# A change to a kernel

A Trainium2 kernel in raw Bass. Each change is traced through the code before it is run; then its result is given, and at the end why.

## The inputs

From the reference program:

~~~python
D_MODEL = 1024
BATCH = 1
SEQ = 256
DEPTH = 2
HEAD_DIM = 64
MIX_WIDTH = D_MODEL
N_HEADS_A = (MIX_WIDTH // 2) // (2 * HEAD_DIM)
DV_A = 2 * HEAD_DIM
N_HEADS_B = (MIX_WIDTH // 2) // HEAD_DIM
DILATED_PATTERNS = ((128, 1), (512, 4), (2048, 16))
N_HEADS_C = (MIX_WIDTH // 2) // HEAD_DIM
MOBA_BLOCK = 256
MOBA_TOPK = 3
MOBA_Q_CHUNK = 16
N_HEADS_D = (MIX_WIDTH // 2) // HEAD_DIM
FORGET_BIAS_INIT = 4.0
Q_BLOCK = 128
NUM_BUCKETS = 32
MAX_DISTANCE = 128
N_BIAS_HEADS = max(N_HEADS_A + N_HEADS_B, N_HEADS_C)
D_FF = -(-8 * D_MODEL // (3 * 256)) * 256
LN_EPS = 1e-5
DEEPNORM_ALPHA = (2 * DEPTH) ** 0.25
DEEPNORM_BETA = (8 * DEPTH) ** -0.25
ATTN_SCALE = HEAD_DIM ** -0.5
AB_SIZES = [N_HEADS_A * 2 * HEAD_DIM, N_HEADS_A * 2 * HEAD_DIM, N_HEADS_A * DV_A,
            N_HEADS_B * HEAD_DIM, N_HEADS_B * HEAD_DIM, N_HEADS_B * HEAD_DIM]
CD_SIZES = [N_HEADS_C * HEAD_DIM] * 3 + [N_HEADS_D * HEAD_DIM] * 3 + [N_HEADS_D]
IN_AB = sum(AB_SIZES)
NA_KH = 8
def setup_inputs(seed=0):
    out = dict(first_inputs(seed))
    for name, value in second_inputs(seed + 1).items():
        if name != "x":
            out[name + "_2"] = value
    return out
def setup_inputs(seed=0):
    import zlib
    import numpy as np
    out = dict(_drawn_inputs(seed))
    spreads = {}
    factors = {'b_ada': 3.955,
     'diff_subln_g': 8.0,
     'forget_b': 32.056,
     'b_ada_2': 2.797,
     'norm_g_2': 8.0,
     'qk_norm_g_2': 8.0,
     'na_rpb_2': 8.0,
     'wa_sink_2': 8.0}
    for name, (base, spread) in spreads.items():
        noise = np.random.default_rng([zlib.crc32(name.encode()), seed]).standard_normal(out[name].shape)
        drawn = base * np.exp(spread * noise) if base else spread * noise
        out[name] = jnp.asarray(drawn.astype(out[name].dtype))
    for name, factor in factors.items():
        out[name] = (out[name] * factor).astype(out[name].dtype)
    return out
~~~

## The kernel

This version passes the check below. Parts that the changes do not touch are left out, as marked.

~~~python
from contextlib import ExitStack
import numpy as np
import concourse.bass as bass
from concourse import mybir
F32 = mybir.dt.float32
F32R = mybir.dt.float32r
ALU = mybir.AluOpType
ACT = mybir.ActivationFunctionType
AX = mybir.AxisListType
P = 128
D = 1024
NT = D // P
T = 256
DFF = 2816
NF = DFF // P
DEPTH = 2
HD = 64
CW = 256
KC = 8
PIECE = 2
SPLIT = 4
RAW = 4
ALPHA = (2 * DEPTH) ** 0.25
LN_EPS, NORM_EPS = 1e-5, 1e-6
SCALE = HD ** -0.5
LAMBDA_INIT = 0.8 - 0.6
NA_H = 8
RPB_H, RPB_W = 15, 31
NEG = -1e30
BIAS_L = 384
AW = 512
AK = KC * CW // AW
AG = KC // AK
N_T5 = 20
NA_ROWS, NA_WIDTH = 7, 128
NA_LINE = 2 * NA_H * NA_ROWS * NA_WIDTH
# ... lines 37 to 83 left out
    def __init__(self, sem, credit=0):
        self.sem, self.total, self.credit = sem, credit, credit
    def take(self, n):
        at = self.total
        self.total += n
        return at
class At:
    def __init__(self, reg, u, unroll, n):
        self.reg, self.u, self.unroll, self.n = reg, u, unroll, n
    def __call__(self, f):
        first = f(self.u)
        if self.reg is None:
            return first
        steps = [f(self.u + self.unroll * k) for k in range(self.n)]
        by = steps[1] - steps[0]
        assert all(b - a == by for a, b in zip(steps, steps[1:])), steps
        return self.reg * by + first if by else first
def each(eng, lo, hi, unroll, body, chain=None, links=0):
    for s in range(lo, hi):
        body(At(None, s, 1, 1))
class Chain:
    def __init__(self, eng, sem):
        self.eng, self.sem, self.k, self.reg, self.per = eng, sem, 0, None, 0
    def enter(self, reg, per):
        self.reg, self.per, self.start = reg, per, self.k
    def leave(self, n):
        assert self.k - self.start == self.per, (self.k - self.start, self.per)
        self.k, self.reg = self.start + n * self.per, None
    def mark(self, ins):
        self.k += 1
        ins.then_inc(self.sem, 1)
        return self.k
    def wait(self, k):
        self.eng.wait_ge(self.sem, self.reg * self.per + k if self.reg is not None else k)
    def link(self, ins):
        self.wait(self.mark(ins))
class Chunk:
    def __init__(self, n, kind, weight, k0, kt, c0, cw, order):
        self.n, self.kind, self.weight = n, kind, weight
        self.k0, self.kt, self.c0, self.cw, self.order = k0, kt, c0, cw, order
        self.pieces = []
class Piece:
    def __init__(self, g, chunk, k0, kt):
        self.g, self.chunk, self.k0, self.kt = g, chunk, k0, kt
class Stage:
    def __init__(self, kind, *, ada=None, bias=None, bias_in=None, chunks=None, diff=None,
                 first=None, gain=None, gain_b=None, gate=None, groups=None, h_wait=None, half=None, hidden=None,
                 hi=None, host=None, items=None, koff=None, ktile=None, last_ln=None, layer=None, hosted=None,
                 mm=None, n=None, name=None, nblk=None, need=None, normed=None, o_wait=None, out=None, pairs=None,
                 q_in=None, qoff=None, qtile=None, ready=None, rmm=None, ro=None, root=None, rows=None, sums=None, scale=None,
                 shift=None, silu=None, sink=None, sq=None, steps=None, take=None, unroll=None, vblk=None,
# ... lines 135 to 139 left out
        self.last_ln, self.layer, self.hosted, self.mm, self.n = last_ln, layer, hosted, mm, n
        self.name, self.nblk, self.need, self.normed, self.o_wait, self.out = name, nblk, need, normed, o_wait, out
        self.pairs, self.q_in, self.qoff, self.qtile, self.ready = pairs, q_in, qoff, qtile, ready
        self.rmm, self.ro, self.root, self.rows, self.sums, self.scale = rmm, ro, root, rows, sums, scale
        self.shift, self.silu, self.sink, self.sq, self.steps = shift, silu, sink, sq, steps
        self.take, self.unroll, self.vblk, self.vcol, self.vrow = take, unroll, vblk, vcol, vrow
        self.vw, self.what, self.x, self.x_out, self.a32 = vw, what, x, x_out, a32
        self.halves, self.sub = halves, sub
class Group:
    def __init__(self, n, tally, done):
        self.n, self.tally, self.done = n, tally, done
class Item:
    def __init__(self, what, chunk, grp, host, n):
        self.what, self.chunk, self.grp, self.host, self.n = what, chunk, grp, host, n
class Rows:
    def __init__(self, chunks, host, grp):
        self.chunks, self.host, self.grp = chunks, host, grp
class Half:
    def __init__(self, n, p, qt, nb, q, k, qoff, koff, vblk, vcol, vw, vrow, bias, sink, diff, out):
        self.n, self.p, self.qt, self.nb, self.q, self.k = n, p, qt, nb, q, k
        self.qoff, self.koff, self.vblk, self.vcol, self.vw, self.vrow = qoff, koff, vblk, vcol, vw, vrow
        self.bias, self.sink, self.diff, self.out = bias, sink, diff, out
        self.units = 1 if diff else 2
        self.slots = 2 if nb == 4 else 1
class Step:
    def __init__(self, g, u, host, gg, ug):
        self.g, self.u, self.host, self.gg, self.ug = g, u, host, gg, ug
def build(nc, a, c, out):
    ctx = ExitStack()
    with ctx:
        _build(nc, ctx, a, c, out)
def _build(nc, ctx, a, c, out):
    def sem(name):
        return ctx.enter_context(nc.semaphore(name))
    def sb(name, shape, dt=F32):
        return ctx.enter_context(nc.sbuf_tensor(name, shape, dt))
    X = sb("X", [P, NT, 2 * T])
    HH = sb("H_hi", [P, NT, 2 * T], F32R)
    HL = sb("H_lo", [P, NT, 2 * T], F32R)
    RAWS = sb("raw_weights", [P, RAW, KC * CW])
    WH = sb("weight_hi", [P, SPLIT, PIECE * CW], F32R)
    WL = sb("weight_lo", [P, SPLIT, PIECE * CW], F32R)
    T1 = sb("tmp1", [P, 2, 2 * T])
    T2 = sb("tmp2", [P, 2, 2 * T])
    RB = sb("rstd", [P, 2 * T])
    ident = sb("ident", [P, P])
    ones = sb("ones", [P, P])
    head_cols = sb("head_cols", [P, 50])
    rotate = sb("rotate", [P, P])
    SILU_C = sb("silu_c", [P, 24])
    C_COLS = sb("c_cols", [P, 24])
    B1 = sb("b_ada_cols", [P, 2, 48])
    B2 = sb("b_ada2_cols", [P, 2, 72])
    G_COLS = sb("gain_cols", [P, 112])
    E_COLS = sb("head_gain_cols", [P, 9])
    AD = [sb("ada0", [P, 48, 1]), sb("ada1", [P, 48, 1]), sb("ada2", [P, 72, 2]), sb("ada3", [P, 72, 2])]
    GS = sb("gain_scale", [P, NT, 2])
    ACC = sb("ada_partial", [P, 2, 2, AW])
    EPS = sb("eps", [P, 2])
    SINK = sb("sink", [P, 16])
    LAM = sb("lam", [P, 8])
    FB = sb("forget_bias", [8, 1])
    NSINK = sb("neg_sink", [P, 16])
    MX = sb("max_part", [P, 4])
    MM = sb("max_all", [P, 4])
    NM = sb("neg_max", [P, 4])
    DS = sb("sink_less_max", [P, 4])
    RS = sb("row_sum", [P, 4])
    ES = sb("sink_exp", [P, 4])
    RI = sb("row_scale", [P, 4])
    base = (nc.sbuf_base + 63) // 64 * 64
    used = {"at": base}
    def region(name, shape, dt=F32, at=None):
        size = 4 * int(np.prod(shape[1:]))
        if at is None:
            at = used["at"]
            used["at"] = at + (size + 31) // 32 * 32
        return nc.alloc_sbuf_tensor_at(name, shape, dt, offset=at)
    AH = region("hidden_hi", [P, NF, 2 * T], F32R)
    AL = region("hidden_lo", [P, NF, 2 * T], F32R)
    used["at"] = base
    QB = region("q", [P, 8, 2 * T])
    KB = region("k", [P, 8, 2 * T])
    VB = region("v", [P, 4 * 640])
    PR = region("probs", [P, 4, 512])
    PT = region("probs_turned", [P, 4, 4, P])
    BT = region("bias", [P, 4096])
    o_at = used["at"]
    OF = region("o_diff", [P, 4, T])
    COS = region("cos", [P, T], at=o_at)
    SIN = region("sin", [P, T], at=o_at + 4 * T)
    dup = [region(f"dup{k}", [P, P], at=o_at + 8 * T + 4 * P * k) for k in range(2)]
    CAUSAL = region("causal", [P, T])
    NEIGH = region("neighbour", [P, T])
    WINDOW = region("window", [P, 2, T])
    assert used["at"] <= nc.sbuf_usable_end and base + 2 * NF * 2 * T * 4 <= nc.sbuf_usable_end
    used["at"] = base
    XIN = region("x_rows", [P, 2, D])
    CIN = region("ctx_rows", [P, 2, D])
    ROWS = [region(f"rows{k}", [n, P]) for k, n in enumerate((120, 72, 72, 112, 9))]
    ONEHOT = region("onehot", [32, BIAS_L])
    TABLE = region("table", [32, N_T5])
    T5MASK = region("t5_mask", [N_T5, BIAS_L])
    T5ROW = region("t5_rows", [N_T5, BIAS_L])
    RPB = region("rpb_rows", [NA_H, 2, NA_ROWS, NA_WIDTH])
    LROW = region("lambda_rows", [P, 4, HD])
    LPROD = region("lambda_prod", [P, 2, HD])
    assert used["at"] <= nc.sbuf_usable_end
    OUTR = XIN
    HEAD_ROWS = PR[0:26, :, :].rearrange("p j n -> p (j n)")
    FD = PR[0:8, 0, 0:T]
    FD_ABS = PR[0:8, 0, T:2 * T]
    FD_MIN = PR[0:8, 1, 0:T]
    FD_ONE = PT[0:8, 0, 0:2, :]
    CUM = BT[0:8, 8 * T:9 * T]
    NCUM = BT[0:8, 9 * T:10 * T]
    NEGSEL = BT[0:8, 10 * T:10 * T + 8 * P].rearrange("h (a p) -> h a p", a=8)
    BANK = [ctx.enter_context(nc.psum_tensor(f"bank{b}", [P, 512], F32)) for b in range(8)]
    PAIR = [(BANK[0], BANK[1]), (BANK[2], BANK[3])]
    B_T, B_STAT, B_ADA = (BANK[4], BANK[5]), BANK[6], BANK[7]
    B_O = (BANK[6], BANK[7])
    t5_dram = nc.dram_tensor("t5_skew", (T5_COPIES, N_T5, BIAS_L), F32, kind="Internal").ap()
    na_lines = nc.dram_tensor("na_lines", (2 * NA_H, NA_ROWS * NA_WIDTH), F32, kind="Internal").ap()
    na_dram = nc.dram_tensor("na_skew", (64, NA_LINE), F32, kind="Internal").ap()
# ... lines 264 to 272 left out
    TURN_BANKS = (3, 4, 5, 6, 1, 0, 3, 4)
# ... lines 274 to 296 left out
    sub_sq, sub_mm, sub_rt = sem("sub_sq"), sem("sub_mm"), sem("sub_root")
# ... lines 298 to 301 left out
    CHUNKS, PIECES, GROUPS, ADA = [], [], [], []
    W = {"ada": [a["w_ada"][0], a["w_ada"][1], a["w_ada_2"][0], a["w_ada_2"][1]]}
    counts = {"a": 0, "f": 0}
    def view(w):
        return w.rearrange("(t p) n -> p t n", p=P)
    def chunk(kind, w, k0, kt, c0, cw=CW, order=None):
        ch = Chunk(len(CHUNKS), kind, w, k0, kt, c0, cw, order)
        CHUNKS.append(ch)
        if kind == "g":
            for k in range(0, kt, PIECE):
                pc = Piece(len(PIECES), ch, k, min(PIECE, kt - k))
                PIECES.append(pc)
                ch.pieces.append(pc)
        else:
            ch.raw_order = counts[kind]
            counts[kind] += 1
        return ch
    def group(engine):
        tally = ev_act if engine == "act" else ev_dve
        g = Group(n=len(GROUPS), tally=tally, done=tally.take(1) + 1)
        GROUPS.append(g)
        return g
    ada_at = {"m": 0, "c": 0}
    ADA_CHUNKS = [24, 24, 36, 36]
    def ada_chunk():
        m, k = ada_at["m"], ada_at["c"]
        ch = chunk("a", view(W["ada"][m]), AK * (k % AG), AK, AW * (k // AG), AW, order=(m, k // AG))
        ADA.append(ch)
        ada_at["c"] += 1
        if ada_at["c"] == ADA_CHUNKS[m]:
            ada_at.update(m=m + 1, c=0)
        return ch
    PLAN = []
    state = {"q_in": 0, "normed": None, "hosted": 0}
    def add(kind, **k):
        now = dict(h_wait=h_ready.total, o_wait=o_done.total, x=x_ready.total,
                   bias_in=bias_in.total, last_ln=False)
        PLAN.append(Stage(kind, **{**now, **k}))
        return PLAN[-1]
    def ada_run(n):
        add("ada", chunks=[ada_chunk() for _ in range(n)], hosted=len(ADA))
    def need(ada, last):
        n = sum(ADA_CHUNKS[:ada]) + D // CW * (last + 1)
        assert n <= len(ADA), (n, len(ADA))
        return n // AG
    def mod(kind, ada, shift, scale, n, gain=None, gain_b=None, last_ln=False):
        s = add(kind, ada=ada, shift=shift, scale=scale, n=n, gain=gain, gain_b=gain_b, last_ln=last_ln,
                need=None if last_ln else need(ada, max(shift, scale)))
        if kind != "mod":
            s.x = x_ready.total
            s.stat_in, s.stat = stat_in.take(8), stat_mm.take(8)
            s.rstd = rstd_sq.take(1)
            if kind == "ln":
                s.mean, s.cen = mean_mm.take(1), centred.take(8)
        if kind == "ln":
            s.x_out = x_ready.take(1)
        if not last_ln:
            s.src = mod_src.take(8) if kind != "mod" else None
            s.hi, s.t2, s.h = (t.take(8) for t in (mod_hi, mod_t2, h_ready))
    def ffn(w_in, w_out, n, ada, gate, half, hosted, first):
        steps, host = [], hosted
        for s in range(NF // 2):
            g = chunk("g", view(w_in), 0, KC, CW * s)
# ... lines 365 to 368 left out
            ready=act_ready.take(11), host=host)
        groups = []
        for m in range(4):
            cs = [chunk("g", view(w_out), k, min(KC, NF - k), CW * m) for k in range(0, NF, KC)]
            groups.append(Rows(chunks=cs, host=ada_chunk() if host and m < 3 else None,
                               grp=group("dve")))
        add("proj", n=n, groups=groups, ada=ada, gate=gate, half=half, hidden=True, first=first,
            ready=act_ready.total, x_out=x_ready.take(1),
            need=need(ada, gate))
    def w_out(w, n, ada, gate, first, hosted):
        groups = [Rows(chunks=[chunk("g", view(w), 0, KC, CW * m)], host=ada_chunk() if m < hosted else None,
                       grp=group("dve")) for m in range(4)]
        add("proj", n=n, groups=groups, ada=ada, gate=gate, half=False, hidden=False, first=first,
            ready=o_done.total, x_out=x_ready.take(1),
            need=need(ada, gate))
    def qkv(w, items, n, hosted, q_n, layer):
        st = add("qkv", n=n, items=[], ready=h_ready.total, first=n == T, layer=layer)
        for c0, what in items:
            if what[0] == "forget":
                st.items.append(Item(what=what, chunk=chunk("f", view(w), 0, KC, c0, 8), grp=None, host=None, n=n))
            else:
                ch = chunk("g", view(w), 0, KC, c0)
                host = ada_chunk() if len(st.items) < hosted else None
                st.items.append(Item(what=what, chunk=ch, grp=group("act"), host=host,
                                     n=q_n if what[0] == "q" else n))
        st.done = ev_act.total
        st.hosted = len(ADA)
        state.update(q_in=st.done, normed=None, hosted=st.hosted)
    def heads(qtile, ktile, vcol, out, bias, sink=None, diff=False, nblk=lambda qt: 4, qoff=0, koff=0, vblk=0,
              vrow=640, vw=P):
        return [Half(n=0, p=p, qt=qt, nb=nblk(qt), q=qtile(p), k=ktile(p), qoff=qoff, koff=koff, vblk=vblk,
                     vcol=vcol(p), vw=vw, vrow=vrow, bias=bias and (lambda hh, p=p, qt=qt: bias(p, hh, qt)),
                     sink=None if sink is None else sink(p), diff=diff, out=out(p))
                for p in range(4) for qt in range(2)]
    def attention(halves, sub=None):
        s = add("attn", halves=halves, sub=sub, **state)
        s.bias_in = bias_in.total
        for n, h in enumerate(halves):
            h.n = n
            h.u, h.ex = scores.take(2), exp_done.take(2)
            h.mx, h.sc = nmax.take(1), scaled.take(1)
            h.sk = sink_done.take(1) if h.sink is not None else None
            h.pb = probs.take(h.units)
            h.second = second.take(1) if h.diff else None
            h.pv = pv_done.take(1)
            h.o = o_done.take(1) if h.qt else o_done.total
        for n, h in enumerate(halves):
            h.tu, h.cp = turned.take(h.slots), copied.take(h.slots)
            if sub and n == sub[1]:
                s.sub_cp = copied.take(2)
        at = 0
        for h in halves:
            h.pt = at
            at += h.slots
    def causal_heads(q, k, vcol, out_tile, bias, diff=False):
        return heads(lambda p: q + p, lambda p: k + p, lambda p: vcol + P * p, lambda p: out_tile + p, bias,
                     diff=diff, nblk=lambda qt: qt + 1, vrow=D)
    def t5(h0):
        def bias(p, hh, qt):
            at = T * h0(p, hh) + (P if qt == 0 else 0)
            return BT[:, at:at + P * (qt + 1)]
        return bias
# ... lines 431 to 437 left out
    add("bias", what="t5", rows=(0, 12), take=bias_in.take(16 * 9))
    attention(causal_heads(0, 0, 0, 0, t5(lambda p, hh: p), diff=True)
              + causal_heads(4, 4, 512, 4, t5(lambda p, hh: 4 + 2 * p + hh)), sub=(10, 11, 12))
    w_out(a["w_o"][0], T, 0, 2, True, 4)
    mod("ln", 0, 3, 4, T, gain=0, gain_b=32)
    ffn(a["w_ffn_in"][0], a["w_ffn_out"][0], T, 0, 5, False, True, True)
    mod("ln", 1, 0, 1, T, gain=8, gain_b=40)
    qkv(a["w_in_cd"][0],
# ... lines 446 to 451 left out
    FORGET = PLAN[-1].halves[8:]
    w_out(a["w_o"][1], T, 1, 2, True, 3)
    mod("ln", 1, 3, 4, T, gain=16, gain_b=48)
    ffn(a["w_ffn_in"][1], a["w_ffn_out"][1], T, 1, 5, False, True, True)
    mod("ln", 1, 0, 0, T, gain=24, gain_b=56, last_ln=True)
    for l in range(DEPTH):
        last = l == DEPTH - 1
        n = 2 * T
        mod("rms", 2 + l, 0, 1, n, gain=64 + 24 * l)
        ffn(a["w_ffn_up_2"][l, 0], a["w_ffn_down_2"][l, 0], n, 2 + l, 2, True, True, False)
        mod("rms", 2 + l, 3, 4, n, gain=64 + 24 * l + 8)
        qkv(a["w_in_2"][l],
            [(0, ("q", 0)), (256, ("q", 2)), (512, ("q", 4)), (768, ("q", 6)), (1024, ("k", 0)),
             (1280, ("k", 2)), (1536, ("v", 0)), (1792, ("v", 256)), (2048, ("kv",))], n, 8, T if last else n, 2 + l)
        add("bias", what="na", layer=l, take=bias_in.take(16 * 39))
        tiles = [(i, 2 * T) for i in (12, 8, 9, 10, 11)] + [(i, T if last else n) for i in (4, 5, 6, 7, 0, 1, 2, 3)]
        add("qk_norm", layer=l, items=tiles, sq=qn_sq.take(13), sums=qn_sums.take(13), mm=qn_mm.take(13),
            root=qn_root.take(1), out=qn_out.take(13), rmm=rope_mm.take(7), ro=rope_out.take(7),
            q_in=state["q_in"], bias_in=bias_in.total)
        state["normed"] = (qn_out.total, rope_out.total)
        halves = heads(lambda p: p, lambda p: p, lambda p: P * p, lambda p: p,
                       lambda p, hh, qt: BT[:, 512 * (2 * p + hh) + T * qt:512 * (2 * p + hh) + T * qt + T])
        halves += heads(lambda p: 4 + p, lambda p: 5 + p // 2, lambda p: 512 + HD * (p // 2), lambda p: 4 + p,
                        lambda p, hh, qt: WINDOW[:, qt, :], sink=lambda p: 8 * l + 2 * p, vw=HD)
        if not last:
            one = dict(nblk=lambda qt: 2, qoff=T, koff=T, vblk=2, bias=None)
            halves += heads(lambda p: p, lambda p: p, lambda p: P * p, lambda p: p, **one)
# ... lines 479 to 483 left out
        mod("rms", 2 + l, 6, 7, n2, gain=64 + 24 * l + 16)
        ffn(a["w_ffn_up_2"][l, 1], a["w_ffn_down_2"][l, 1], n2, 2 + l, 8, True, not last, False)
    add("finish")
    assert len(ADA) == sum(ADA_CHUNKS), len(ADA)
    def raw_ap(n, kt, cw):
        return RAWS[:, n % RAW, 0:kt * cw].rearrange("p (t n) -> p t n", t=kt)
    def wait_landed(eng, at, f):
        eng.wait_ge(landed[f(at.u).n % RAW], at(lambda s: 16 * (f(s).n // RAW + 1)))
    def wait_split(eng, at, f):
        eng.wait_ge(lo_done[f(at.u).g % 2], at(lambda s: f(s).g // 2 + 1))
    def split_low(eng, at, f):
        p = f(at.u)
        ch = p.chunk
        eng.wait_ge(hi_done, at(lambda s: f(s).g + 1))
        eng.tensor_tensor(WL[:, p.g % SPLIT, 0:p.kt * CW].rearrange("p (t n) -> p t n", n=CW),
                          raw_ap(ch.n, ch.kt, CW)[:, p.k0:p.k0 + p.kt, :],
                          WH[:, p.g % SPLIT, 0:p.kt * CW].rearrange("p (t n) -> p t n", n=CW).bitcast(F32),
                          ALU.subtract).then_inc(lo_done[p.g % 2], 1)
    def ahead(at, f, split, late):
        p = f(at.u)
        if p.g + SPLIT >= len(PIECES):
            return
        if PIECES[p.g + SPLIT].chunk.n - p.chunk.n > RAW:
            late.append(p.g + SPLIT)
        else:
            split(at, lambda s: PIECES[f(s).g + SPLIT])
    def wait_slot(eng, at, f):
        if f(at.u).n < RAW:
            return
        before = lambda s: CHUNKS[f(s).n - RAW]
        if before(at.u).kind == "g":
            wait_split(eng, at, lambda s: before(s).pieces[-2])
            if at.reg is not None:
                eng.sem_inc(sp_waited, 1)
            wait_split(eng, at, lambda s: before(s).pieces[-1])
        else:
            eng.wait_ge(ada_used if before(at.u).kind == "a" else forget_used,
                        at(lambda s: before(s).raw_order + 1))
        if at.reg is not None:
            eng.sem_inc(sp_waited, 1)
    def unroll(s):
        return 4 if s.host else 2
    act_waited, pool_waited, sp_waited = sem("act_waited"), sem("pool_waited"), sem("sp_waited")
    def wait_apart(eng, on, value, count):
        eng.wait_ge(on, value)
        eng.sem_inc(count, 1)
# ... lines 530 to 532 left out
        def load(at, f):
            ch = f(at.u)
            wait_slot(sp, at, f)
            src = ch.weight[:, ch.k0:ch.k0 + ch.kt, bass.ds(at(lambda s: f(s).c0), ch.cw)]
            sp.dma_start(raw_ap(ch.n, ch.kt, ch.cw), src).then_inc(landed[ch.n % RAW], 16)
        def load_one(ch):
            load(At(None, 0, 1, 1), lambda s: ch)
        def ffn_in(s):
            def step(at):
                load(at, lambda k: s.steps[k].g)
                if s.host:
                    load(at, lambda k: s.steps[k].host)
                load(at, lambda k: s.steps[k].u)
            step(At(None, 0, 1, 1))
            step(At(None, 1, 1, 1))
            each(sp, 2, 10, unroll(s), step)
            step(At(None, 10, 1, 1))
# ... lines 550 to 577 left out
        for s, after in zip(PLAN, PLAN[1:] + [None]):
# ... lines 579 to 602 left out
        def const(dst, src):
            pool.dma_start(dst, src).then_inc(const_in, 16)
# ... lines 605 to 628 left out
        def low(s):
            def tile(at):
                par = at.u % 2
                t = at(lambda k: k)
                pool.wait_ge(mod_hi.sem, at(lambda k: s.hi + k + 1))
                pool.wait_ge(mod_t2.sem, at(lambda k: s.t2 + k + 1))
                pool.tensor_tensor(HL[:, bass.ds(t, 1), 0:s.n], T2[:, par:par + 1, 0:s.n],
                                   HH[:, bass.ds(t, 1), 0:s.n].bitcast(F32), ALU.subtract
                                   ).then_inc(h_ready.sem, 1)
            each(pool, 0, 8, 2, tile)
        def ffn_in(s):
            def step(at):
                t = at(lambda k: 2 * k)
                pool.wait_ge(act_hi.sem, at(lambda k: s.hi + k + 1))
                pool.tensor_tensor(AL[:, bass.ds(t, 2), 0:s.n], T2[:, :, 0:s.n],
                                   AH[:, bass.ds(t, 2), 0:s.n].bitcast(F32), ALU.subtract
                                   ).then_inc(act_ready.sem, 1)
            each(pool, 0, 10, unroll(s), step)
            step(At(None, 10, 1, 1))
# ... lines 648 to 662 left out
    def _(pe):
        closed, one = {"at": 0}, At(None, 0, 1, 1)
        def mm(o, w, x, start, stop):
            return pe.matmul(o, w, x, start=start, stop=stop, skip_group_check=True)
        def product(o, kt, wh, wl, xh, xl, start, stop):
            mm(o, wh, xh, start, False)
            mm(o, wh, xl, False, False)
            return mm(o, wl, xh, False, stop)
        def ada(at, f):
            close(f(at.u).raw_order)
        def close(a):
            while closed["at"] < a // AG:
                sum_rows(closed["at"])
                closed["at"] += 1
        def sum_rows(g):
            nv = 1 if ADA[AG * g].order[0] < 2 else 2
            pe.wait_ge(ada_used, AG * (g + 1))
            if g > 0:
                pe.wait_ge(ada_out, g)
            for j in range(AW // P):
                for v in range(nv):
                    ins = mm(B_ADA[:, j * nv + v:j * nv + v + 1],
                             ACC[:, g % 2, v, j * P:(j + 1) * P], ones[:, 0:1], True, True)
            ins.then_inc(ada_sum, 1)
        def wait_bank(at, f):
            g = f(at.u)
            if g.n >= 2:
                before = lambda s: GROUPS[f(s).n - 2]
                pe.wait_ge(before(at.u).tally.sem, at(lambda s: before(s).done))
        def features(at, f, grp, kt_all, k_base, xh, xl, n, width=2, left=None, ready=None):
            ch = f(at.u)
# ... lines 694 to 708 left out
        def tokens(ch, grp, n, col, cw, bank_of, at_col):
            def part(wh, wl, k, kk):
                for tt in range(n // P):
                    o = bank_of(tt)[:, at_col(tt):at_col(tt) + cw]
                    first = kk == 0 and at_col(tt) == 0
                    h, lo = HH[:, kk, tt * P:(tt + 1) * P], HL[:, kk, tt * P:(tt + 1) * P]
                    mm(o, h, wh[:, k, col:col + cw], first, False)
                    mm(o, h, wl[:, k, col:col + cw], False, False)
                    ins = mm(o, lo, wh[:, k, col:col + cw], False, kk == KC - 1)
                return ins
            return part
        def modulated(last):
            return lambda kk: pe.wait_ge(h_ready.sem, last - NT + kk + 1)
        def qkv(s):
            for it in s.items:
                ch, grp = it.chunk, it.grp
                ready = modulated(s.ready) if it is s.items[0] else None
                if it.what[0] == "forget":
                    wait_landed(pe, one, lambda _: ch)
                    w = raw_ap(ch.n, KC, 8)
                    for k in range(KC):
                        mm(B_STAT[0:8, 0:T], w[:, k, :], HH[:, k, 0:T].bitcast(F32), k == 0, False)
                        ins = mm(B_STAT[0:8, 0:T], w[:, k, :], HL[:, k, 0:T].bitcast(F32), False, k == KC - 1)
                    ins.then_inc(forget_used, 1)
                    continue
# ... lines 734 to 743 left out
                if it.host:
                    ada(one, lambda _: it.host)
            if s.hosted:
                close(s.hosted)
        def ffn_in(s):
            def step(at, ready=None):
                wait_bank(at, lambda k: s.steps[k].gg)
                features(at, lambda k: s.steps[k].g, s.steps[at.u].gg, KC, 0, HH, HL, s.n, ready=ready)
                if s.host:
                    ada(at, lambda k: s.steps[k].host)
                wait_bank(at, lambda k: s.steps[k].ug)
                features(at, lambda k: s.steps[k].u, s.steps[at.u].ug, KC, 0, HH, HL, s.n)
            step(At(None, 0, 1, 1), modulated(s.h_wait))
            each(pe, 1, 11, unroll(s), step)
        def proj(s, norm):
            xh, xl, kt = (AH, AL, NF) if s.hidden else (HH, HL, NT)
            if not s.hidden:
                pe.wait_ge(o_done.sem, s.ready)
            def hidden(kk):
                if kk % 2 == 0:
                    pe.wait_ge(act_ready.sem, s.ready - NF // 2 + kk // 2 + 1)
            def two(at):
                for b in range(2):
                    grp = lambda k: s.groups[2 * k + b]
                    wait_bank(at, lambda k: grp(k).grp)
                    for j in range(len(grp(0).chunks)):
                        features(at, lambda k: grp(k).chunks[j], grp(at.u).grp, kt, KC * j, xh, xl, s.n,
                                 ready=hidden if s.hidden and at.u == 0 and b == 0 else None)
                    if grp(at.u).host:
                        ada(at, lambda k: grp(k).host)
                    if b or at.u:
                        sums(norm, 2 * at.u + b - 1, s.groups[2 * at.u + b - 1].grp.done)
            for k in range(2):
                two(At(None, k, 1, 1))
        def setup():
            pe.wait_ge(rows_in, 16 * 14)
            at = 0
            for r in ROWS:
                n = r.shape[0]
                ins = pe.transpose(BANK[0][:, at:at + n], r[:, :], ident[0:n, 0:n])
                at += n
            ins.then_inc(setup_mm, 1)
            pe.wait_ge(const_in, 16 * 9)
            mm(BANK[2][0:N_T5, 0:BIAS_L], TABLE[:, :], ONEHOT[:, :], True, True).then_inc(setup_mm, 1)
            pe.wait_ge(tokens_in, 32)
            for i, b in enumerate(TURN_BANKS):
# ... lines 790 to 792 left out
                for t in range(2):
                    for q in range(2):
                        ins = pe.transpose(BANK[b][:, T * t + P * q:T * t + P * q + P],
                                           src[:, q, P * (2 * k + t):P * (2 * k + t + 1)], ident[:, :])
                ins.then_inc(setup_mm, 1)
        def sums(s, m, done=None):
            for t in (2 * m, 2 * m + 1):
                if s.kind == "ln":
                    if done:
                        pe.wait_ge(ev_dve.sem, done)
                    ins = mm(B_STAT[:, 0:s.n], ones[:, :], X[:, t, 0:s.n], t == 0, t == NT - 1)
                    if t == NT - 1:
                        ins.then_inc(mean_mm.sem, 1)
                elif s.kind == "rms":
                    squares(s, t, B_STAT)
        def squares(s, t, bank):
            pe.wait_ge(stat_in.sem, s.stat_in + t + 1)
            mm(bank[:, 0:s.n], ones[:, :], T1[:, t % 2, 0:s.n], t == 0, t == NT - 1).then_inc(stat_mm.sem, 1)
        def stats(s, before):
            pe.wait_ge(x_ready.sem, s.x)
            for m in range(3 if before.kind == "proj" else 0, 4):
                sums(s, m)
            if s.kind == "ln":
                for t in range(NT):
                    squares(s, t, B_T[0])
        def qk_norm(s):
            for i, (t, w) in enumerate(s.items):
                pe.wait_ge(qn_sq.sem, s.sq + i + 1)
                mm(B_STAT[0:26, 0:w], head_cols[:, 24 - 2 * t:50 - 2 * t], T1[:, i % 2, 0:w], i == 0, i == 12
                   ).then_inc(qn_sums.sem, 1)
            pe.wait_ge(bias_in.sem, s.bias_in)
            pe.wait_ge(qn_rstd, s.layer + 1)
            for i, (t, w) in enumerate(s.items):
                if i >= 2:
                    pe.wait_ge(qn_out.sem, s.out + i - 1)
                mm(B_T[i % 2][:, 0:w], HEAD_ROWS[:, P * t:P * t + P], RB[0:26, 0:w], True, True).then_inc(qn_mm.sem, 1)
            for r in range(5):
                pe.wait_ge(qn_out.sem, s.out + (1, 6, 7, 8, 9)[r])
                if r >= 2:
                    pe.wait_ge(rope_out.sem, s.ro + r - 1)
                src = QB[:, 3 + r, 0:T] if r else KB[:, 4, 0:T]
                mm(BANK[2 + r % 2][:, 0:T], rotate[:, :], src, True, True).then_inc(rope_mm.sem, 1)
            pe.wait_ge(rope_out.sem, s.ro + 1)
            for kv in range(2):
                mm(BANK[kv][:, :], dup[kv][:, :], KB[:, 4, :], True, True).then_inc(rope_mm.sem, 1)
        def attn(s):
            def score(h):
                nk, at = P * h.nb, h.qoff + P * h.qt
                forget = h in FORGET
                if h is FORGET[0]:
                    pe.wait_ge(fg_cum, 2)
                    pe.wait_ge(fg_sel, 16)
                pe.wait_ge(exp_done.sem, h.ex - 2)
                for hh in range(2):
                    half = slice(HD * hh, HD * hh + HD)
                    o = BANK[2 * (h.n % 2) + hh]
                    ins = mm(o[:, 0:nk], QB[half, h.q, at:at + P], KB[half, h.k, h.koff:h.koff + nk], True,
                             not forget)
                    if forget:
                        sel = NEGSEL[:, 2 * h.p + hh, :]
                        mm(o[:, 0:nk], sel, CUM[:, 0:nk], False, False)
                        for b in range(h.nb):
                            ins = mm(o[:, P * b:P * b + P], NCUM[:, P * h.qt:P * h.qt + P], sel, False, b == h.nb - 1)
                    ins.then_inc(scores.sem, 1)
            def turn(h):
                for k in range(h.slots):
                    bank = B_T[h.cp % 2 if k == 0 else (h.cp + 1) % 2]
                    pe.wait_ge(copied.sem, h.cp + k - 1)
                    col = 0
                    for hh in range(h.units) if h.slots == 1 else (k,):
                        pe.wait_ge(probs.sem, h.pb + hh + 1)
                        for b in range(h.nb):
                            ins = pe.transpose(bank[:, col:col + P], PR[:, 2 * (h.n % 2) + hh, P * b:P * b + P],
                                               ident[:, :])
                            col += P
                    ins.then_inc(turned.sem, 1)
            def values(h, pair):
                vb = VB[:, 0:4 * 640 if h.vrow == 640 else 2 * h.vrow].rearrange("p (b n) -> p b n", n=h.vrow)
                pe.wait_ge(copied.sem, h.cp + h.slots)
                if h.qt == 0:
                    pe.wait_ge(o_done.sem, h.o - 1)
                o = B_O[pair % 2][:, P * h.qt:P * h.qt + P]
                for b in range(h.nb):
                    for hh in range(h.units):
                        pt = PT[:, (h.pt + hh) % 4, b, :] if h.slots == 2 else PT[:, h.pt % 4, hh * h.nb + b, :]
                        vc = h.vcol + (HD * hh if h.vw == P and not h.diff else 0)
                        w = P if h.diff else HD
                        ins = mm(o if h.diff else o[HD * hh:HD * hh + HD, :], vb[:, h.vblk + b, vc:vc + w], pt,
                                 b == 0, b == h.nb - 1)
                ins.then_inc(pv_done.sem, 1)
            def sub_sums():
                for j in range(2):
                    pe.wait_ge(sub_sq, j + 1)
                    pe.wait_ge(copied.sem, s.sub_cp + j - 1)
                    mm(B_T[(s.sub_cp + j) % 2][:, :], ones[:, :], T1[:, j, :], True, True).then_inc(sub_mm, 1)
            pe.wait_ge(ev_act.sem, s.q_in)
            if s.normed:
                pe.wait_ge(qn_out.sem, s.normed[0])
                pe.wait_ge(rope_out.sem, s.normed[1])
            pe.wait_ge(ada_out, s.hosted // AG)
            hs = s.halves
            score(hs[0])
            score(hs[1])
            for i, h in enumerate(hs):
                if i + 2 < len(hs):
                    score(hs[i + 2])
                turn(h)
                if i:
                    values(hs[i - 1], (i - 1) // 2)
                if s.sub and i == s.sub[1]:
                    sub_sums()
            values(hs[-1], (len(hs) - 1) // 2)
        def finish(s):
            pe.wait_ge(x_ready.sem, s.x)
            for b in range(4):
                q, f0 = b // 2, 4 * (b % 2)
                for t in range(4):
                    ins = pe.transpose(BANK[b][:, P * t:P * t + P], X[:, f0 + t, P * q:P * q + P], ident[:, :])
                ins.then_inc(out_mm, 1)
        for before, s, after in zip([None] + PLAN, PLAN, PLAN[1:] + [None]):
            if s.kind == "setup":
                setup()
            elif s.kind == "ada":
                for ch in s.chunks:
                    ada(one, lambda _, ch=ch: ch)
                close(s.hosted)
            elif s.kind in ("ln", "rms"):
                stats(s, before)
            elif s.kind == "qkv":
                qkv(s)
            elif s.kind == "ffn_in":
                ffn_in(s)
            elif s.kind == "proj":
                proj(s, after)
# ... lines 927 to 933 left out
    def _(act):
# ... lines 935 to 937 left out
        def split(at, f):
            p = f(at.u)
            ch = p.chunk
            wait_landed(act, at, lambda s: f(s).chunk)
            act.wait_ge(piece_used.sem, at(lambda s: f(s).g + 1))
            act.activation(WH[:, p.g % SPLIT, 0:p.kt * CW].rearrange("p (t n) -> p t n", n=CW),
                           raw_ap(ch.n, ch.kt, CW)[:, p.k0:p.k0 + p.kt, :], ACT.Copy).then_inc(hi_done, 1)
        def flush():
            while late:
                g = late.pop(0)
                split(one, lambda _: PIECES[g])
        def used(at, f):
            act.wait_ge(piece_used.sem, at(lambda s: f(s).g + SPLIT + 1))
        def rows(dst, src):
            act.dma_start(dst, src).then_inc(rows_in, 16)
        def setup():
# ... lines 954 to 956 left out
            rows(ROWS[0][24:120, :], a["b_ada"].rearrange("l (t p) -> (l t) p", p=P))
            rows(ident[:, :], c["ident"])
            rows(ones[:, :], c["ones"])
            for l in range(2):
                rows(ROWS[1 + l][:, :], a["b_ada_2"][l].rearrange("(t p) -> t p", p=P))
# ... lines 962 to 982 left out
        def square(s, t):
            act.wait_ge(stat_mm.sem, s.stat + t - 1)
            act.activation(T1[:, t % 2, 0:s.n], X[:, t, 0:s.n], ACT.Square).then_inc(stat_in.sem, 1)
        def squares(s, m, done):
            if s.kind == "rms":
                act.wait_ge(ev_dve.sem, done)
                for t in (2 * m, 2 * m + 1):
                    square(s, t)
        def stats(s, before):
            act.wait_ge(x_ready.sem, s.x)
            for t in range(6 if s.kind == "rms" and before.kind == "proj" else 0, NT):
                if s.kind == "ln":
                    act.wait_ge(centred.sem, s.cen + t + 1)
                square(s, t)
            act.wait_ge(stat_mm.sem, s.stat + NT)
            bank, eps = (B_T[0], EPS[:, 0:1]) if s.kind == "ln" else (B_STAT, EPS[:, 1:2])
            act.activation(RB[:, 0:s.n], bank[:, 0:s.n], ACT.Sqrt, bias=eps, scale=1.0 / D).then_inc(rstd_sq.sem, 1)
        def modulate(s):
# ... lines 1001 to 1016 left out
        def qkv(s):
            if s.layer == 0:
                act.wait_ge(skew_out, 48)
            for it in s.items:
# ... lines 1021 to 1046 left out
            def hidden_hi(at):
                t = at(lambda k: 2 * k)
                wait_apart(act, act32.sem, at(lambda k: s.a32 + k + 1), act_waited)
                act.activation(AH[:, bass.ds(t, 2), 0:n], T2[:, :, 0:n], ACT.Copy).then_inc(act_hi.sem, 1)
# ... lines 1051 to 1065 left out
        def proj(s, norm):
            for m, g in enumerate(s.groups):
                for ch in g.chunks:
                    for p in ch.pieces:
                        ahead(one, lambda _: p, split, late)
                    if m and ch is g.chunks[0]:
                        squares(norm, m - 1, s.groups[m - 1].grp.done)
        def forget_logs():
            act.wait_ge(forget_used, 1)
            act.activation(FD, B_STAT[0:8, 0:T], ACT.Identity, bias=FB[:, 0:1]).then_inc(fg_x, 1)
            act.wait_ge(fg_abs, 1)
            chain.link(act.activation(FD_ABS, FD_ABS, ACT.Exp, scale=-1.0))
            act.activation(FD_ABS, FD_ABS, ACT.Ln, bias=1.0).then_inc(fg_exp, 1)
        def qk_norm(s):
            act.wait_ge(ev_act.sem, s.q_in)
            for i, (t, w) in enumerate(s.items):
                if i >= 2:
                    act.wait_ge(qn_sums.sem, s.sums + i - 1)
                src = QB[:, t, 0:w] if t < 8 else KB[:, t - 8, 0:w]
                act.activation(T1[:, i % 2, 0:w], src, ACT.Square).then_inc(qn_sq.sem, 1)
            act.wait_ge(qn_sums.sem, s.sums + 13)
            act.activation(RB[0:26, :], B_STAT[0:26, :], ACT.Sqrt, bias=EPS[0:26, 1:2], scale=1.0 / HD
                           ).then_inc(qn_root.sem, 1)
        def attn(s):
            hs = s.halves
            def exp(h):
                first = 2 * (h.n % 2)
                act.wait_ge(nmax.sem, h.mx + 1)
                if h.n >= 2:
                    before = hs[h.n - 2]
                    act.wait_ge(turned.sem, before.tu + before.slots)
                if h.sink is not None:
                    act.activation(ES[:, first:first + 2], DS[:, first:first + 2], ACT.Exp).then_inc(sink_done.sem, 1)
                for hh in range(2):
                    j, nk = first + hh, P * h.nb
                    act.activation(PR[:, j, 0:nk], BANK[j][:, 0:nk], ACT.Exp, bias=NM[:, j:j + 1],
                                   accum_out=RS[:, j:j + 1]).then_inc(exp_done.sem, 1)
            def copy(h):
                for k in range(h.slots):
                    nb = h.nb if h.slots == 2 else h.units * h.nb
                    slot = h.pt + k
                    act.wait_ge(turned.sem, h.tu + k + 1)
                    if slot >= 4:
                        reader = [g for g in hs if g.pt <= slot - 4 < g.pt + g.slots][0]
                        act.wait_ge(pv_done.sem, reader.pv + 1)
                    bank = B_T[(h.cp + k) % 2]
                    act.activation(PT[:, slot % 4, 0:nb, :], bank[:, 0:P * nb].rearrange("p (b n) -> p b n", n=P),
                                   ACT.Copy).then_inc(copied.sem, 1)
            def sub_squares():
                for j in range(2):
                    act.wait_ge(o_done.sem, hs[4 * j + 3].o + 1)
                    act.activation(T1[:, j, :].rearrange("p (t n) -> p t n", t=2), OF[:, 2 * j:2 * j + 2, :], ACT.Square
                                   ).then_inc(sub_sq, 1)
            def sub_roots():
                for j in range(2):
                    act.wait_ge(sub_mm, j + 1)
                    ins = act.activation(T2[:, j, :], B_T[(s.sub_cp + j) % 2][:, :], ACT.Sqrt, bias=EPS[:, 0:1],
                                         scale=1.0 / P)
                    ins.then_inc(copied.sem, 1)
                act.wait_ge(copied.sem, s.sub_cp + 2)
                act.sem_inc(sub_rt, 1)
            exp(hs[0])
            for i, h in enumerate(hs):
                if i + 1 < len(hs):
                    exp(hs[i + 1])
                copy(h)
                if s.sub and i == s.sub[0]:
                    sub_squares()
                if s.sub and i == s.sub[1]:
                    sub_roots()
        for before, s, after in zip([None] + PLAN, PLAN, PLAN[1:] + [None]):
# ... lines 1137 to 1160 left out
    def _(dve):
# ... lines 1162 to 1165 left out
        def split(at, f):
            split_low(dve, at, f)
        def flush():
            while late:
                g = late.pop(0)
                split(one, lambda _: PIECES[g])
        def used(at, f):
            dve.wait_ge(piece_used.sem, at(lambda s: f(s).g + SPLIT + 1))
# ... lines 1174 to 1197 left out
        def ahead_of(at, f, host=None):
            n = len(f(at.u).pieces)
            for i in range(n):
                ahead(at, lambda k: f(k).pieces[i], split, late)
                if host:
                    ada(at, host, i, n)
        def close(a):
            while closed["read"] < a // AG:
                columns(closed["read"])
                closed["read"] += 1
        def columns(g):
            m, at = ADA[AG * g].order
            nv, n = 1 if m < 2 else 2, AW // P
            bias = (B1 if m < 2 else B2)[:, m % 2, :]
            dve.wait_ge(ada_sum, g + 1)
            b = bias[:, n * at:n * at + n]
            if nv == 2:
                b = b[:, :, None].broadcast_to([P, n, 2])
                o, i = AD[m][:, n * at:n * at + n, :], B_ADA[:, 0:2 * n].rearrange("p (c v) -> p c v", v=2)
            else:
                o, i = AD[m][:, n * at:n * at + n, 0], B_ADA[:, 0:n]
            dve.tensor_tensor(o, i, b, ALU.add).then_inc(ada_out, 1)
# ... lines 1220 to 1242 left out
        def lambdas():
            dve.wait_ge(setup_mm, 2)
            dve.tensor_tensor(T5ROW[:, :], BANK[2][0:N_T5, 0:BIAS_L], T5MASK[:, :], ALU.add).then_inc(t5_rows, 1)
            pairs = LROW[:, :, :].rearrange("p (a b) d -> p a b d", b=2)
            chain.link(dve.tensor_tensor(LPROD[:, :, :], pairs[:, :, 0, :], pairs[:, :, 1, :], ALU.mult))
            dve.tensor_reduce(LAM[:, 0:2], LPROD[:, :, :], AX.X, ALU.add).then_inc(lam_sum, 1)
            dve.wait_ge(lam_exp, 1)
            ins = dve.scalar_tensor_tensor(out=LAM[:, 4:5], in0=LAM[:, 3:4], scalar=LAMBDA_INIT, in1=LAM[:, 2:3],
                                           op0=ALU.subtract, op1=ALU.subtract)
            chain.link(ins)
            dve.sem_inc(region_free, 1)
            dve.wait_ge(setup_act, 8)
        def flat(ap):
            return ap.rearrange("p o n -> p (o n)")
# ... lines 1257 to 1302 left out
            def step(at):
                ahead_of(at, lambda k: s.steps[k].g, (lambda k: s.steps[k].host) if s.host else None)
                ahead_of(at, lambda k: s.steps[k].u)
                used(at, lambda k: s.steps[k].u.pieces[-1])
                dve.wait_ge(silu_g.sem, at(lambda k: s.silu + k + 1))
                dve.wait_ge(act_ready.sem, at(lambda k: s.ready + k))
                pair = PAIR[s.steps[at.u].ug.n % 2]
                for j in range(2):
                    ins = dve.tensor_tensor(T2[:, j, 0:n], T1[:, j, 0:n], pair[j][:, 0:n], ALU.mult)
                ins.then_inc(act32.sem, 1)
                dve.wait_ge(act32.sem, at(lambda k: s.a32 + k + 1))
                dve.sem_inc(ev_dve.sem, 1)
# ... lines 1315 to 1349 left out
        def sub_norm():
            dve.wait_ge(sub_rt, 1)
            for j in range(2):
                o, r = OF[:, 2 * j:2 * j + 2, :], T2[:, j, :].rearrange("p (t n) -> p t n", t=2)
                chain.link(dve.reciprocal(r, r))
                chain.link(dve.scalar_tensor_tensor(out=o, in0=o, scalar=E_COLS[:, 0:1], in1=r, op0=ALU.mult,
                                                    op1=ALU.mult))
                chain.link(dve.tensor_copy(HH[:, 2 * j:2 * j + 2, 0:T], o))
                chain.link(dve.tensor_tensor(HL[:, 2 * j:2 * j + 2, 0:T], o,
                                             HH[:, 2 * j:2 * j + 2, 0:T].bitcast(F32), ALU.subtract))
# ... lines 1360 to 1372 left out
        def qk_norm(s):
# ... lines 1374 to 1378 left out
            for i, (t, w) in enumerate(s.items):
                x = QB[:, t, 0:w] if t < 8 else KB[:, t - 8, 0:w]
                k = 1 + 4 * s.layer + (0 if t < 4 else 2 if t < 8 else 1 if t < 12 else 3)
                dve.wait_ge(qn_mm.sem, s.mm + i + 1)
                dve.scalar_tensor_tensor(out=x, in0=x, scalar=E_COLS[:, k:k + 1], in1=B_T[i % 2][:, 0:w],
                                         op0=ALU.mult, op1=ALU.mult).then_inc(qn_out.sem, 1)
# ... lines 1385 to 1451 left out
            def join(h):
                first, nk = 2 * (h.n % 2), P * h.nb
                dve.wait_ge(second.sem, h.second + 1)
                dve.scalar_tensor_tensor(out=PR[:, first, 0:nk], in0=PR[:, first, 0:nk], scalar=RI[:, first:first + 1],
                                         in1=PR[:, first + 1, 0:nk], op0=ALU.mult, op1=ALU.add).then_inc(probs.sem, 1)
            def take(h, pair):
                o = B_O[pair % 2][:, 0:T]
                dve.wait_ge(pv_done.sem, h.pv + 1)
                if h.diff:
                    dve.tensor_copy(OF[:, h.out, :], o).then_inc(o_done.sem, 1)
                else:
                    hi, lo = HH[:, h.out, h.qoff:h.qoff + T], HL[:, h.out, h.qoff:h.qoff + T]
                    chain.link(dve.tensor_copy(hi, o))
                    dve.tensor_tensor(lo, o, hi.bitcast(F32), ALU.subtract).then_inc(o_done.sem, 1)
# ... lines 1466 to 1512 left out
_INS = ["x", "c", "rel_bias", "w_ada", "b_ada", "ln_g", "ln_b", "w_in_ab", "diff_lambda", "diff_subln_g",
        "w_in_cd", "forget_b", "w_o", "w_ffn_in", "w_ffn_out", "c_2", "ctx_2", "c_ctx_2", "w_ada_2", "b_ada_2",
        "norm_g_2", "w_ffn_up_2", "w_ffn_down_2", "w_in_2", "w_out_2", "qk_norm_g_2", "na_rpb_2", "wa_sink_2"]
def kernel(**inputs):
# ... lines 1517 to 1520 left out
    for name in _INS:
        v = np.ascontiguousarray(inputs[name])
        arrays[f"in_{name}_dram"] = v
        a[name] = nc.dram_tensor(f"in_{name}_dram", v.shape, mybir.dt.from_np(v.dtype), kind="ExternalInput").ap()
    for name, v in shape_constants().items():
        v = np.ascontiguousarray(v, dtype=np.float32)
        arrays[f"const_{name}_dram"] = v
        c[name] = nc.dram_tensor(f"const_{name}_dram", v.shape, F32, kind="ExternalInput").ap()
    out = nc.dram_tensor("out_0_dram", (1, T, D), F32, kind="ExternalOutput").ap()
# ... lines 1530 to 1533 left out
~~~

## The check

Each version is built for the chip and then run in the instruction-level simulator with its race detector on. The run must end, and the outputs must be finite and agree with the reference within bounds. A version can fail by a data race, a semaphore race, a deadlock, NaN or inf, wrong values, a read of memory that it has not written, or a refusal by the build. The simulator fills memory that was never written with NaN and refuses most reads of bytes that still belong to an earlier tile.

## Change 1, to the kernel above

~~~diff
--- before.py
+++ after.py
@@ -332,7 +332,7 @@
             ada_at.update(m=m + 1, c=0)
         return ch
     PLAN = []
-    state = {"q_in": 0, "normed": None, "hosted": 0}
+    state = {"q_in": 0, "normed": None, "hosted": 0, "layer": 0}
     def add(kind, **k):
         now = dict(h_wait=h_ready.total, o_wait=o_done.total, x=x_ready.total,
                    bias_in=bias_in.total, last_ln=False)
@@ -393,7 +393,7 @@
                                      n=q_n if what[0] == "q" else n))
         st.done = ev_act.total
         st.hosted = len(ADA)
-        state.update(q_in=st.done, normed=None, hosted=st.hosted)
+        state.update(q_in=st.done, normed=None, hosted=st.hosted, layer=layer)
     def heads(qtile, ktile, vcol, out, bias, sink=None, diff=False, nblk=lambda qt: 4, qoff=0, koff=0, vblk=0,
               vrow=640, vw=P):
         return [Half(n=0, p=p, qt=qt, nb=nblk(qt), q=qtile(p), k=ktile(p), qoff=qoff, koff=koff, vblk=vblk,
@@ -836,6 +836,10 @@
             for kv in range(2):
                 mm(BANK[kv][:, :], dup[kv][:, :], KB[:, 4, :], True, True).then_inc(rope_mm.sem, 1)
         def attn(s):
+            def busy(h, n):
+                after_sub = s.sub and h.n in (s.sub[1] + 1, s.sub[1] + 2)
+                for _ in range(n if h.nb < 4 and h.vrow == D and not after_sub else 0):
+                    mm(B_T[h.cp % 2][:, 0:P], ident[:, :], ones[:, :], True, True)
             def score(h):
                 nk, at = P * h.nb, h.qoff + P * h.qt
                 forget = h in FORGET
@@ -894,8 +898,10 @@
             score(hs[0])
             score(hs[1])
             for i, h in enumerate(hs):
+                busy(h, 5)
                 if i + 2 < len(hs):
                     score(hs[i + 2])
+                busy(h, 5)
                 turn(h)
                 if i:
                     values(hs[i - 1], (i - 1) // 2)
~~~

### Trace

1. Hunks in diff order.
 - `state` gains the key `"layer": 0`.
 - `qkv` stores `layer` there. `attention` spreads `**state` into `add("attn", ...)`, so attention stages now carry `layer`.
 - PE `attn` gains `busy(h, n)`: n fp32 matmuls of `ident` by `ones` into `B_T[h.cp % 2][:, 0:P]` (BANK[4] or BANK[5]), with no semaphore.
 - The loop calls `busy(h, 5)` before and after `score(hs[i + 2])`, both ahead of `turn(h)`.

2. Does the extra keyword build? `Stage.__init__` takes `layer=None` and stores it. The `now` dict in `add` has no `layer`, and `attention` passes `halves` and `sub` beside `**state`, so no keyword repeats there. The other printed uses read `state["q_in"]` and `state["normed"]` by key. `busy` does not read `layer`. Some dispatch lines are left out.

3. Which halves are busy? `causal_heads` gives `vrow=D` and `nblk=qt + 1`, so nb is 1 or 2. Later heads use `vrow=640` and are skipped. Stage 1 has 16 halves with n = 0..15; `sub=(10, 11, 12)` excludes n = 12 and 13. That leaves 14 halves × 10 = 140 matmuls. The second attention's construction is partly left out; its `FORGET` halves are printed as `halves[8:]`. With `sub` None, `after_sub` is None and the condition still works.

4. Are the operands legal? Both are [128,128] F32 in SBUF; the output is 128 fp32 columns, 512 bytes of one 2 KiB bank, written by TensorE. `ident` and `ones` are loaded under `rows_in`, and PE setup waits `rows_in, 16 * 14` before its first transpose. PE already uses `ones` in its sums. Closed.

5. Can `busy` overwrite transposes that ACT has not copied? The guarding wait in `turn`, `pe.wait_ge(copied.sem, h.cp + k - 1)`, comes after `busy`, so an earlier wait must cover it. All these halves have slots 1. Take stage-relative cp = n. For i = 2 the bank is 0, last used by h0. Iteration 1 ended with `values(hs[0])`, which waits `copied.sem` ≥ `h.cp + h.slots` = 1, so copy 0 is finished. For i = 7 the bank is 1, last used by h5; `values(hs[5])` in iteration 6 waited for 6. This value equals `turn(h7)`'s own 7 − 1 = 6. The hazard is covered for every ordinary i ≥ 2.

6. What about the inserted sub sums? h11.cp = 11, `sub_cp` = 12, so h12.cp = 14, h13.cp = 15, h14.cp = 16, h15.cp = 17. Sums 12 and 13 use banks 0 and 1. Before h12, PE has only waited up to 11 and could meet a live sum; n = 12 is excluded. Before h13, `values(hs[11])` waits 12 and `turn(h12)` waits 13, which does not cover sum 13; n = 13 is excluded. Before h14, `values(hs[12])` waits 15, covering copies 0..14; its bank last held h12. Before h15, `values(hs[13])` waits 16. For h11, h9's copy was waited for in iteration 10. The two exclusions are exactly the needed ones.

7. What of i = 0 and 1, with no prior `values`? Earlier BANK[4]/[5] users are setup turns, `ln` squares and previous attention. The previous stage ended with `values(hs[-1])`, which waits for its last copy. The `ln` Sqrt that reads `B_T[0]` increments `rstd_sq` and feeds modulation; PE's `qkv` waits `h_ready` before using the result, though some modulate lines are left out. Setup evacuation is counted by `setup_act`, with DVE waiting for 8 in `lambdas`; PE later waits `ada_out` and `ev_act`. Exact setup placement is partly unseen, but no printed line leaves a reader open.

8. Do the new writes spoil later data or accumulation bits? `busy` uses start True in a bank that has no open sum there: scores use BANK[0..3], values BANK[6..7]. The Trainium skill says `first_mm` clears bits over its bank and quadrants only, and that MATMULs complete in program order. `turn(h)` then overwrites the columns later copied, before `turned` increments. Dummy values therefore reach no reader.

9. Could counts or progress change? `busy` neither waits nor increments, so no cycle or threshold changes. `score` keeps its `exp_done` wait, and its banks are disjoint from `busy`'s.

10. The forecast is a pass. The riskiest access is `busy` ahead of `turn`'s wait; `values(hs[i - 2])` with `copied.sem` closes it, and the sub exclusion closes the exception. The remaining doubt is the hidden setup and second-attention lines.

Verdict before the run: it passes the check (chance of passing: 91 in 100).

### Result

The version passed the check. It also gave the right result on a Trainium2 chip.

## Why change 1 passed

A near version failed with a data race:

~~~text
PsumBankConflict: PSUM bank conflict (core 0): PE WRITE(bank5) and the earlier Activation READ(bank5) both use PSUM bank 5, partitions 0-31, and nothing orders them: the earlier instruction is Activation instruction #150 and engine PE is only synchronized with Activation instructions through #149.
Prior Instruction I-18722 : ACT Activation wait:S[sub_mm]>=2 out=[dt.float32@tmp2_set+512:[[1024, 128], [1, 512]]] in=[dt.float32@bank5_set:[[512, 128], [1, 512]], dt.float32@eps_set:[[2, 128], [1, 1]], 0.0078125, 0] func=ActivationFunctionType.Sqrt  update:S[turned_copied]++1
[cut]
~~~

From that version to this one:

~~~diff
--- before.py
+++ after.py
@@ -838,5 +838,5 @@
         def attn(s):
             def busy(h, n):
-                after_sub = s.sub and h.n == s.sub[1] + 1
+                after_sub = s.sub and h.n in (s.sub[1] + 1, s.sub[1] + 2)
                 for _ in range(n if h.nb < 4 and h.vrow == D and not after_sub else 0):
                     mm(B_T[h.cp % 2][:, 0:P], ident[:, :], ones[:, :], True, True)
~~~

The weakest place is `busy` writing `B_T[h.cp % 2]` ahead of `turn`'s wait on `copied`. In ordinary halves, `values(hs[i - 2])` in the previous iteration has already waited for the copy of the bank's last user.

The sub sums break this, because `s.sub_cp = copied.take(2)` inserts counts 12 and 13 between h11 and h12. With stage-relative counts, h13.cp is 15, so it uses bank 5, which also holds the second sub sum. ACT's Sqrt must read that sum before `copied` reaches 14. By h13's first `busy`, PE has waited only for 13, in `turn(h12)`.

`h.n in (s.sub[1] + 1, s.sub[1] + 2)` skips h12 and h13. At h14, `values(hs[12])` has already waited for 15.

The near version excluded only `s.sub[1] + 1`. Its message names a PE write of bank 5 against the Sqrt that waits `S[sub_mm]>=2`, with PE synchronized one ACT instruction short (#149, not #150). That fits h13's `busy`, although the half is likely rather than named.

The rule comes from the message and is also in the Trainium skill: two engines may not touch one PSUM bank and quadrant unordered. The near version's run on a chip is not shown; this version also gave the right result on a chip.

The trace in hindsight. The forecast was right. Step 6 decided it, recounting the inserted sums and finding both exclusions needed.

Step 6 has one false count: "Before h12, PE has only waited up to 11". `sub_sums` also waits `s.sub_cp + j - 1`, which is 12 at j = 1. The first Sqrt needs 13, so excluding h12 is still required. Step 2 also has a slip that changes nothing: the printed line assigns `state["normed"]` by key, it does not read it.

Step 7 rested partly on left-out setup and modulate lines, and step 3 left the second attention's construction open. The pass settles both for the simulator, and the chip run gave the right result there.

To carry over. When unsynchronized PE writes are placed ahead of a wait on a rotating PSUM bank, recount which earlier wait covers the bank's last reader. Do this especially where extra users, such as the sub sums here, are inserted into the rotation, and for every half until the ordinary lag holds again.
